# A change to a kernel

A Trainium2 kernel in raw Bass. Each change is traced through the code before it is run; then its result is given, and at the end why.

## The inputs

From the reference program:

~~~python
D_MODEL = 1024
BATCH = 1
SEQ = 1024
DEPTH = 1
DEC_BATCH = 8
DEC_SEQ = 8
PAST_LEN = 4096
PAGE_SIZE = 128
MLA_HEADS = 8
NOPE_DIM = 64
ROPE_DIM = 32
V_DIM = 64
Q_LORA = 384
KV_LORA = 256
MLA_WIDTH = MLA_HEADS * V_DIM
MLA_SCALE = (NOPE_DIM + ROPE_DIM) ** -0.5
ROPE_THETA = 10000.0
Q_BLOCK = 128
CONV_DIM = D_MODEL // 2
CONV_WIDTH = 3
MEM_LEN = 256
X_HEADS = 4
X_HEAD_DIM = 128
X_WIDTH = X_HEADS * X_HEAD_DIM
X_SCALE = X_HEAD_DIM ** -0.5
N_BRANCH = 3
NORM_EPS = 1e-6
DEEPNORM_ALPHA = (2 * DEPTH) ** 0.25
DEEPNORM_BETA = (8 * DEPTH) ** -0.25
NEG_INF = -1e30
SPLIT_SIZES = (Q_LORA, KV_LORA, ROPE_DIM, MLA_WIDTH,
               CONV_DIM, CONV_DIM, CONV_DIM, CONV_DIM,
               X_WIDTH, X_WIDTH, N_BRANCH * D_MODEL)
IN_COLS = int(sum(SPLIT_SIZES))
SPLIT_POINTS = tuple(int(v) for v in np.cumsum(SPLIT_SIZES)[:-1])
kernel_name = "hybrid_mla_shortconv_memxattn_step"
~~~

The reference program's inputs, by name, type and shape:

~~~text
x_prompt: float32 [1, 1024, 1024]
x_sample: float32 [8, 8, 1024]
mem_prompt: float32 [1, 256, 1024]
cache_ckv: float32 [1, 320, 128, 256]
cache_kr: float32 [1, 320, 128, 32]
cache_conv: float32 [1, 8, 2, 512]
cache_mem_k: float32 [1, 8, 256, 4, 128]
cache_mem_v: float32 [1, 8, 256, 4, 128]
page_table: int32 [8, 32]
w_in: float32 [1, 1024, 7328]
q_norm_g: float32 [1, 384]
kv_norm_g: float32 [1, 256]
w_uq: float32 [1, 384, 768]
w_uk: float32 [1, 256, 8, 64]
w_uv: float32 [1, 256, 8, 64]
conv_w: float32 [1, 3, 512]
w_mk: float32 [1, 1024, 512]
w_mv: float32 [1, 1024, 512]
w_p_mla: float32 [1, 512, 1024]
w_p_conv: float32 [1, 512, 1024]
w_p_x: float32 [1, 512, 1024]
w_o: float32 [1, 1024, 1024]
ln_g: float32 [1, 1024]
ln_b: float32 [1, 1024]
~~~

## The kernel

This version passes the check below. Parts that the changes do not touch are left out, as marked.

~~~python
from contextlib import ExitStack
import numpy as np
import concourse.bass as bass
from concourse import mybir
F32 = mybir.dt.float32
F32R = mybir.dt.float32r
I32 = mybir.dt.int32
ALU = mybir.AluOpType
ACT = mybir.ActivationFunctionType
AX = mybir.AxisListType.X
P = 128
BANK = 512
# ... lines 13 to 15 left out
SEQ, DECB, DECS, MEM = 1024, 8, 8, 256
CONV_W = 3
NS = DECB * DECS
T = SEQ + NS
NPT = SEQ // P
NT = NPT + 1
PAST, PAGE = 4096, 128
NPAGES = PAST // PAGE
H, NOPE, ROPE, VD = 8, 64, 32, 64
QK = NOPE + ROPE
HALF = ROPE // 2
QL, KVL = 384, 256
QT, CT = QL // P, KVL // P
MLAW, CONVD, XH, XD = H * VD, D // 2, 4, 128
XW = XH * XD
LAT = QL + KVL + ROPE
# ... lines 32 to 35 left out
NEG = -1e30
# ... lines 37 to 58 left out
    def __call__(self, name, shape, dt=F32):
# ... lines 60 to 65 left out
def project_latents(nc, ps, a, k, at):
# ... lines 67 to 76 left out
    k["uq"], k["ukv"] = m("p2_uq", [P, QT, H * QK]), m("p2_kv", [P, 2, CT, H * VD])
# ... lines 78 to 86 left out
    assert w_at + 4 * (2 * QT * H * QK + 4 * CT * H * VD) <= w_at + 8 * KT * LAT
    m = Map(nc, w_at)
    k["uqh"], k["uql"] = m("p2_uqh", [P, QT, H * QK], F32R), m("p2_uql", [P, QT, H * QK], F32R)
    k["kvh"], k["kvl"] = m("p2_kvh", [P, 2, CT, H * VD], F32R), m("p2_kvl", [P, 2, CT, H * VD], F32R)
# ... lines 91 to 96 left out
    krt, krs = m("p2_krt", [P, NT, ROPE]), m("p2_krs", [P, NT, ROPE])
    k["kr"] = m("p2_kr", [P, NT, ROPE])
# ... lines 99 to 108 left out
    def t_place(n):
        return (n % (NGR // 2)) // 2, n // (NGR // 2), slice(n % 2 * GW, (n % 2 + 1) * GW)
    w_in = a["w_in"][0]
    with ExitStack() as c:
# ... lines 113 to 118 left out
        blank = f32(wlq[:, KT - 1, 0:BANK])
# ... lines 120 to 130 left out
        def _(sp):
# ... lines 132 to 140 left out
            def t_store(n):
                z, _ = t_set(n)
                kt, pp, cols = t_place(n)
                cols = slice(pp * PW + cols.start, pp * PW + cols.stop)
# ... lines 145 to 147 left out
            def b_store(n):
                blk, part, pp = n // 4, n // 2 % 2, n % 2
                kh, th = ((0, 0), (1, 0), (1, 1))[blk]
                tiles = -((2 * pp + th + 1) * -PW // P)
                sp.wait_ge((xh_done, xl_done)[part], tiles)
                src = (xh, xl)[part][:, kh * KH:(kh + 1) * KH, (2 * pp + th) * PW:(2 * pp + th + 1) * PW]
# ... lines 154 to 202 left out
        def _(pe):
# ... lines 204 to 218 left out
            def latents(i, chunks):
                r, b = rows(i), 4 + 2 * (i % 2)
                tok = slice(i * P, i * P + r)
# ... lines 222 to 226 left out
                for t in chunks:
# ... lines 228 to 236 left out
                    for n, (out, x, w) in enumerate(products):
                        on = dict(start=(t == 0 and n == 0), stop=(t == KT - 1 and n == len(products) - 1),
                                  skip_group_check=(i == NT - 1))
# ... lines 240 to 267 left out
            for h in range(XH):
                for n, (t0, tn) in enumerate(PIECES):
# ... lines 270 to 272 left out
                    wc = slice(h * P, (h + 1) * P)
# ... lines 274 to 335 left out
        def _(dve):
# ... lines 337 to 342 left out
            def x_lo(i):
# ... lines 344 to 346 left out
                tok = slice(i * P, i * P + r)
# ... lines 348 to 350 left out
            def make(n):
# ... lines 352 to 356 left out
                elif n < 4:
# ... lines 358 to 424 left out
            for tt, r in ((slice(0, NPT), P), (slice(NPT, NT), NS)):
                dve.tensor_tensor(krt[0:r, tt], raw[0:r, tt], k["cos"][0:r, tt], ALU.mult)
                dve.tensor_tensor(krs[0:r, tt, 0:HALF], raw[0:r, tt, HALF:ROPE], k["sin"][0:r, tt, 0:HALF], ALU.mult)
                dve.tensor_tensor(krs[0:r, tt, HALF:ROPE], raw[0:r, tt, 0:HALF], k["sin"][0:r, tt, HALF:ROPE],
# ... lines 429 to 437 left out
        def _(pool):
            for u in range(NW):
                hi, lo, t = halves(u)
                pool.wait_ge(wh_done, u + 1)
                mine = slice(0, CUT if u < KT else XW)
# ... lines 443 to 449 left out
def key_ends(k, u):
    cols = slice(u // 4 * BANK, (u // 4 + 1) * BANK)
    _, _, kh, kl = k["split"]
    return k["kT"][:, u % 4, cols], kh[0:NOPE, 0, cols], kl[0:NOPE, 0, cols]
def key_bank(u):
    return 7 if u == 7 else 6
def keys_product(pe, ps, k, u):
    tokens = slice(u // 4 * BANK, (u // 4 + 1) * BANK)
    pair = slice(u % 4 * P, (u % 4 + 1) * P)
    for t in range(CT):
        for n, (w, x) in enumerate(((k["kvh"], k["gh"]), (k["kvl"], k["gh"]), (k["kvh"], k["gl"]))):
            last = pe.matmul(ps[:, key_bank(u), :], w[:, 0, t, pair], x[:, t, tokens],
                             start=(t == 0 and n == 0), stop=(t == CT - 1 and n == 2))
    last.then_inc(k["k_done"], 1)
def keep_keys(nc, ps, k, u):
    nc.scalar.wait_ge(k["k_done"], u + 1)
    return nc.scalar.activation(key_ends(k, u)[0], ps[:, key_bank(u), :], ACT.Copy).then_inc(k["k_kept"], 1)
def make_qkv(nc, ps, a, k, at, block):
    uqh, uql, kvh, kvl, kr, tok = k["uqh"], k["uql"], k["kvh"], k["kvl"], k["kr"], k["tok"]
    assert at <= k["qkv_at"] - 4 * (2 * QT * H * QK + 4 * CT * H * VD)
    ch = Map(nc, at)("p2_ch", [P, 2, QT, P], F32R)
    m = Map(nc, k["qkv_low"])
    t1, t2 = m("p2_t1", [P, H, ROPE]), m("p2_t2", [P, H, ROPE])
    cl = m("p2_cl", [P, 2, QT, P], F32R)
    assert m.at <= k["high"]
    gh, gl = k["gh"], Map(nc, k["qkv_at"])("p2_gl", [P, CT, SEQ], F32R)
    k["gl"] = gl
    m = Map(nc, k["qkv_at"] + 2 * 4 * 2 * (QT + CT) * P)
    qh, ql = m("p3_qh", [QK, 2, SEQ], F32R), m("p3_ql", [QK, 2, SEQ], F32R)
    kh, kl = m("p3_kh", [QK, 2, SEQ], F32R), m("p3_kl", [QK, 2, SEQ], F32R)
    k["split"] = qh, ql, kh, kl
    k["split_at"] = k["qkv_at"] + 2 * 4 * 2 * (QT + CT) * P
# ... lines 482 to 484 left out
    with ExitStack() as c:
# ... lines 486 to 489 left out
        q_kept, k_kept, v_kept = sem("q_kept"), sem("k_kept"), sem("v_kept")
        k |= {"k_done": k_done, "k_kept": k_kept, "v_kept": v_kept, "qkv_turned": turned}
# ... lines 492 to 495 left out
        def head_ends(n):
            part = HEAD_PARTS[n]
            cols = slice((part % 2) * BANK, (part % 2 + 1) * BANK)
            bank = (2, 3, 0, 1)[n]
            if part < 2:
                return ps[0:QK, bank, :], [qh[:, 0, cols]], [ql[:, 0, cols]]
            return (ps[0:ROPE, bank, :], [kh[NOPE:QK, s, cols] for s in range(2)],
                    [kl[NOPE:QK, s, cols] for s in range(2)])
# ... lines 504 to 513 left out
        def _(pe):
            def turn(p):
# ... lines 516 to 520 left out
                for t in range(QT + CT):
# ... lines 522 to 524 left out
                if i == NPT:
                    last = pe.transpose(ps[0:ROPE, 2 * s + 1, CT * P:CT * P + r], kr[0:r, i, :], k["ident"][0:r, 0:r])
                last.then_inc(turned, 1)
            def queries(p):
# ... lines 529 to 533 left out
                for half in range(2):
                    cols = slice(half * 4 * QK, (half + 1) * 4 * QK)
                    for t in range(QT):
# ... lines 537 to 542 left out
                        for n, (out, x, w) in enumerate(products):
                            last = pe.matmul(ps[0:out, (4 if p else 6) + half, 0:4 * QK], x, w[:, t, cols],
                                             start=(t == 0 and n == 0), stop=(t == QT - 1 and n == len(products) - 1),
                                             skip_group_check=(p == 0))
                last.then_inc(q_done, 1)
            def values(p):
# ... lines 549 to 552 left out
                tokens = slice((p - 1) * P, p * P)
                for t in range(CT):
                    for n, (x, w) in enumerate(((gh, kvh), (gh, kvl), (gl, kvh))):
                        last = pe.matmul(ps[:, 7, :], x[:, t, tokens], w[:, 1, t, :],
                                         start=(t == 0 and n == 0), stop=(t == CT - 1 and n == 2))
                last.then_inc(v_done, 1)
            def keys(u):
                if u:
                    pe.wait_ge(k_kept, u)
# ... lines 562 to 591 left out
        def _(act):
            def hi(p):
# ... lines 594 to 599 left out
                c1 = ps[:, 2 * s + 1, 0:CT * P].rearrange("p (t w) -> p t w", w=P)
# ... lines 601 to 603 left out
                else:
                    nc.scalar.activation(k["cnT"][:, :, :], c1[:, :, 0:r], ACT.Copy)
                    last = nc.scalar.activation(k["krT"][:, :], ps[0:ROPE, 2 * s + 1, CT * P:CT * P + r], ACT.Copy)
                last.then_inc(ch_done, 1)
            def keep_q(p):
# ... lines 609 to 611 left out
                if p == 0:
                    for half in range(2):
                        cols = slice(half * 4 * QK, (half + 1) * 4 * QK)
# ... lines 615 to 620 left out
                for half in range(2):
                    cols = slice(half * 4 * QK, (half + 1) * 4 * QK)
# ... lines 623 to 657 left out
        def _(dve):
            def lo(p):
# ... lines 660 to 664 left out
                c1 = ps[:, 2 * s + 1, 0:CT * P].rearrange("p (t w) -> p t w", w=P)
                low = cl[:, s, :, 0:r] if p else ch[:, s, :, NS:2 * NS]
                last = dve.tensor_tensor(low, c0[:, :, 0:r], f32(ch[:, s, :, 0:r]), ALU.subtract)
                if p:
                    tokens = slice((p - 1) * P, p * P)
                    last = dve.tensor_tensor(gl[:, :, tokens], c1, f32(gh[:, :, tokens]), ALU.subtract)
                last.then_inc(cl_done, 1)
            def rope(p):
                i = order[p]
                r = rows(i)
                if p == 0:
                    dve.wait_ge(q_low_kept, 1)
                    for half in range(2):
                        cols = slice(half * 4 * QK, (half + 1) * 4 * QK)
# ... lines 679 to 685 left out
                cos = k["cos"][0:r, i, :].unsqueeze(1).broadcast_to([r, H, ROPE])
                sin = k["sin"][0:r, i, :].unsqueeze(1).broadcast_to([r, H, ROPE])
                dve.tensor_tensor(t1[0:r], qr, cos, ALU.mult)
                dve.tensor_tensor(t2[0:r, :, 0:HALF], qr[:, :, HALF:ROPE], sin[:, :, 0:HALF], ALU.mult)
                dve.tensor_tensor(t2[0:r, :, HALF:ROPE], qr[:, :, 0:HALF], sin[:, :, HALF:ROPE], ALU.mult).then_inc(q_rope, 1)
# ... lines 691 to 715 left out
def prompt_attention(nc, ps, a, k, at, block):
# ... lines 717 to 720 left out
    qh, ql, kh, kl = k["split"]
    PR, PT, LAG = 8, 4, 3
    QB = 2 * P
    pr = m("p3_pr", [P, PR, SEQ])
    pt = m("p3_pt", [P, PT, BANK])
# ... lines 726 to 729 left out
    NB = len(blocks)
# ... lines 731 to 735 left out
    after = lambda n: n - (2, 2, 2, 3, 3, 2, 2, 3)[n % NPT]
    assert all(n_chunks(n) == 1 for n in range(NU) if n % NPT in (2, 3, 6, 7))
    def turns(g):
        h = g // 4 + 1
        return [("turn", h, part) for part in ((1,), (2, 3), (0,), ())[g % 4]] if g < NB and h < H else []
    PAIRS = [[((0, 0), (0, 1)), ((0, 2), (0, 3))], [((1, 0), (2, 0))], [((2, 1), (2, 2))], [((3, 0), (3, 1))]]
    def pairs(g):
        if not 0 <= g < NB:
# ... lines 744 to 749 left out
    for g in range(NB + LAG):
# ... lines 751 to 753 left out
    turn_no = {r: c for c, r in enumerate([r for g in range(NB) for r in turns(g)])}
    block_end = [place[("chunk", g, j)] + 1 for g, (_, j) in enumerate(blocks)]
    def members(item):
        _, g, m = item
        h, j = blocks[g]
        both = [(2 * m, 0), (2 * m, 1), (2 * m + 1, 0), (2 * m + 1, 1)]
        return both if m < j else [both[0], both[1], both[3]]
    with ExitStack() as c:
# ... lines 762 to 768 left out
        k_kept, v_kept = k["k_kept"], k["v_kept"]
# ... lines 770 to 774 left out
        def turn_ends(item):
            _, n, part = item
            cols = slice((part % 2) * BANK, (part % 2 + 1) * BANK)
            if part < 2:
                return ps[0:QK, 4 + place[item] % 2, :], qh[:, n % 2, cols], ql[:, n % 2, cols]
            raw = k["kT"][n % 2 * NOPE:(n % 2 + 1) * NOPE, n // 2, cols]
            return raw, kh[0:NOPE, n % 2, cols], kl[0:NOPE, n % 2, cols]
# ... lines 782 to 792 left out
        def _(pe):
# ... lines 794 to 813 left out
            def scores(n):
                h, i = units[n]
                s, b = h % 2, bank_of(n)
                if h and n % NPT == 0:
                    pe.wait_ge(lo_done, 4 * h - 1)
                elif h and n % NPT == 2:
                    pe.wait_ge(lo_done, 4 * h)
                if n >= 2:
                    pe.wait_ge(exped, after(n) + 1)
                elif n == 0:
                    pe.wait_ge(k["h_low"], len(HEAD_PARTS))
                    pe.wait_ge(k["first_low"], 2)
                q = slice(i * P, (i + 1) * P)
                for ck in range(i // 4 + 1):
                    k0, kn = ck * BANK, min(BANK, (i + 1) * P - ck * BANK)
                    for j, (x, w) in enumerate(((qh, kh), (qh, kl), (ql, kh))):
                        last = pe.matmul(ps[:, b + ck, 0:kn], x[:, s, q], w[:, s, k0:k0 + kn],
                                         start=(j == 0), stop=(j == 2))
                last.then_inc(scored, 1)
            def values(item):
                _, g, m = item
                h, j = blocks[g]
                c = chunk_no[item]
                wait_out(pe, item)
                if c == 0:
                    pe.wait_ge(k_kept, H)
                    pe.wait_ge(v_kept, NPT)
                if m == 0 and g >= 2:
                    pe.wait_ge(y_done, g - 1)
                on = dict(start=(m == 0), stop=(m == j))
                pe.matmul(ps[0:VD, 6 + g % 2, 0:QB], k["v"][:, 2 * m, h, :], pt[:, c % PT, 0:QB], **on)
                q0 = 0 if m < j else P
                last = pe.matmul(ps[VD:2 * VD, 6 + g % 2, q0:QB], k["v"][:, 2 * m + 1, h, :],
                                 pt[:, c % PT, QB:2 * QB - q0], **on)
                last.then_inc(valued, 1)
            behind = []
            for g in range(NB + LAG):
                if g < NB:
                    scores(2 * g)
                if not pairs(g - LAG):
                    scores(2 * g + 1)
                    for item in by_pe(g):
                        turn(item)
                if g == 0:
                    pe.wait_ge(k_kept, 6)
                    keys_product(pe, ps, k, 6)
                elif g == 1:
                    pe.wait_ge(v_kept, NPT)
                    keys_product(pe, ps, k, 7)
                for x, pair in enumerate(pairs(g - LAG)):
                    for item in pair:
                        turn_probs(item)
                    if x == 0 and g < NB:
                        scores(2 * g + 1)
                    if x == 0:
                        for item in by_pe(g):
                            turn(item)
                    for item in behind:
                        values(item)
                    behind = pair
            for item in behind:
                values(item)
        @block.scalar
        def _(act):
            def high(item):
                if item[2] < 2:
                    act.wait_ge(turned, place[item] + 1)
                else:
                    act.wait_ge(k_kept, H // 2 + item[1] // 2 + 1)
                if item[1] >= 2:
                    act.wait_ge(scored, (item[1] - 1) * NPT)
                src, hi, _ = turn_ends(item)
                nc.scalar.activation(hi, src, ACT.Copy).then_inc(hi_done, 1)
            def keep(item):
                c = chunk_no[item]
                act.wait_ge(turned, place[item] + 1)
                if c >= PT:
                    act.wait_ge(valued, c - PT + 1)
                src, dst = chunk_ends(item)
                nc.scalar.activation(dst, src, ACT.Copy).then_inc(pt_act, 1)
            def exp(n):
                w, b = (units[n][1] + 1) * P, bank_of(n)
                act.wait_ge(maxed, n + 1)
                if n >= PR:
                    act.wait_ge(turned, block_end[(n - PR) // 2])
                    act.wait_ge(recd, n - PR + 1)
                src = ps[:, b:b + n_chunks(n), :].rearrange("p b w -> p (b w)")
                nc.scalar.activation(pr[:, n % PR, 0:w], src[:, 0:w], ACT.Exp, bias=nmax[:, n % PR:n % PR + 1],
                                     accum_out=tot[:, n % PR:n % PR + 1]).then_inc(exped, 1)
            def keep_low(g):
                q0 = 0 if blocks[g][1] else P
                act.wait_ge(valued, chunk_no[("chunk", g, blocks[g][1])] + 1)
                if g >= 2:
                    act.wait_ge(y_done, g - 1)
                nc.scalar.activation(low[:, g % 2, q0:QB], ps[VD:2 * VD, 6 + g % 2, q0:QB], ACT.Copy).then_inc(low_done, 1)
            for g in range(NB + LAG + 1):
                mine = [item for item in chunks(g - LAG) if chunk_no[item] % 2 == 0]
                if 1 <= g <= NB and g != 2:
# ... lines 912 to 916 left out
                if g < NB:
# ... lines 918 to 927 left out
        def _(dve):
# ... lines 929 to 964 left out
            for g in range(NB + LAG + 1):
                mine = [item for item in chunks(g - LAG) if chunk_no[item] % 2 == 1]
                if 1 <= g <= NB:
                    recip(2 * g - 2)
                if g < NB:
# ... lines 970 to 972 left out
                if 1 <= g <= NB:
                    recip(2 * g - 1)
                if g < NB:
# ... lines 976 to 989 left out
G = NPAGES // 4
NG = DECB * G
S, LAG, AHEAD, NSC, IN_FLIGHT = 4, G, 6, G + 4, 4
# ... lines 993 to 995 left out
def decode_space(nc, k, at):
    e = {}
    m = Map(nc, at)
    e["qlat"], e["qrope"] = m("p5_qlat", [P, CT, DECB, H * DECS]), m("p5_qrope", [P, DECB, H * DECS])
    e["mask"] = m("p5_mask", [H * DECS, DECB, NS])
    e["rows"], e["rot_rows"] = m("p5_rows", [P, NR, 2], I32), m("p5_rot_rows", [P, NR], I32)
    e["row_in"] = m("p5_row_in", [P, 1])
    e["raw_r"] = m("p5_rawr", [P, RAWR, ROTK * ROPE])
# ... lines 1004 to 1010 left out
    e["q_rows"] = Map(nc, k["q_rows_at"])("p5_q_rows", [P, 2, KVL // 32, H * DECS])
# ... lines 1012 to 1014 left out
    e["kT"], e["rT"] = m("p5_kT", [P, 2 * S, 4, KVL // 32, 32]), m("p5_rT", [P, 2 * S, 4, 32])
    return e
KEYS_EARLY = (7, 11, 15, 19, 23, 27, 32, 32)
def key_slot(n):
    return (n + S) % (2 * S)
def raw_slot(h):
    return (h + NAT - 2) % NAT
def turn_key_group(dve, e, n):
    h, part = n // 2, slice(n % 2 * 4, n % 2 * 4 + 4)
# ... lines 1024 to 1026 left out
def turn_rotary(dve, e, n):
# ... lines 1028 to 1030 left out
    return dve.transpose(e["rT"][:, x:x + 2].rearrange("p x a w -> p (x a w)"),
                         e["raw_r"][:, r % RAWR, half * ROWK * ROPE:(half + 1) * ROWK * ROPE])
# ... lines 1033 to 1050 left out
def cross_prompt(nc, ps, a, k, at, e, clear_old, block):
# ... lines 1052 to 1054 left out
    wuk, qlat, qrope = k["ukv"][:, 0], e["qlat"], e["qrope"]
# ... lines 1056 to 1059 left out
    pr, pt = m("p4_pr", [P, PR, MEM]), m("p4_pt", [P, 2, MT, BANK])
# ... lines 1061 to 1066 left out
    assert m.at <= TOP - 4 * 2 * CT * H * VD
# ... lines 1068 to 1071 left out
    with ExitStack() as c:
# ... lines 1073 to 1085 left out
        e["prompt_y"], e["prompt_out"], e["prompt_units"] = y_kept, o_done, NU // 4
        @block.sync
        def _(sp):
# ... lines 1089 to 1096 left out
            for t in range(CT):
                for z in range(4):
                    sp.dma_start(k["q_kept"][:, :, 4 * t + z, :].rearrange("b r w -> r b w"),
                                 qlat[32 * z:32 * (z + 1), t, :, :]).then_inc(q_stored, 16)
            sp.wait_ge(q_stored, 16 * 4 * CT)
# ... lines 1102 to 1109 left out
        def _(pe):
# ... lines 1111 to 1133 left out
            for t in range(CT):
# ... lines 1135 to 1141 left out
            for t in range(CT):
# ... lines 1143 to 1157 left out
            def scores(n):
                i, h = units[n]
                if n >= 3:
                    pe.wait_ge(exped, n - 2)
                pe.matmul(ps[:, n % 3, 0:MEM], k["qx"][:, h, i * P:(i + 1) * P], kT[:, h, :],
                          start=True, stop=True).then_inc(scored, 1)
# ... lines 1164 to 1183 left out
            for n in range(NU + 6):
                if n < NU:
                    scores(n)
# ... lines 1187 to 1191 left out
        def _(act):
# ... lines 1193 to 1225 left out
            def keep_y(f):
                i, h = units[4 * f]
                act.wait_ge(o_done, f + 1)
                nc.scalar.activation(k["y_x"][:, h, i * P:i * P + BANK], ps[:, 5 + f % 2, :], ACT.Copy).then_inc(y_kept, 1)
# ... lines 1230 to 1237 left out
        def _(dve):
            by_seq = lambda x: x.rearrange("p b (h w) -> p h b w", w=DECS)
            def mem_low(z):
                dve.wait_ge(mh_done, z + 1)
                cols = slice(2 * z, 2 * z + 2)
# ... lines 1243 to 1254 left out
            for j in range(4):
                last = dve.tensor_copy(by_seq(qrope[j * ROPE:(j + 1) * ROPE]),
                                       q[NOPE:QK].rearrange("p h (b w) -> p h b w", w=DECS))
            last.then_inc(q_kept, 1)
            dve.wait_ge(uk_turned, 1)
            for z in range(2):
                for t in range(CT):
# ... lines 1262 to 1275 left out
            for t in range(CT):
                last = dve.tensor_copy(by_seq(qlat[:, t]),
                                       ps[:, LAT_BANK[t], :].rearrange("p (h b w) -> p h b w", b=DECB, w=DECS))
# ... lines 1279 to 1335 left out
def late_space(nc, k, e, at, dec_at):
# ... lines 1337 to 1342 left out
    assert m.at <= at + 4 * (2 * NT * ROPE + CT * NS + NS + KVL) == dec_at
# ... lines 1344 to 1354 left out
        lo = x_at + X_AT[blk, part] * X_BLOCK
        size = 4 * ROWK * KVL
        assert e["raw_r_end"] <= lo and lo + X_BLOCK <= e["end"] + NAT * size
        lo -= e["end"]
        slots = range(max(lo, 0) // size, (lo + X_BLOCK - 1) // size + 1)
        return 2 * max(max(h for h in range(NH) if raw_slot(h) == s) for s in slots) + 2
    late["x_free"] = x_free
    return late
def decode_attention(nc, ps, a, k, at, e, late, clear_old, block):
    R = H * DECS
    HK = BANK // 2
    NB = KVL // 32
    raw_c, raw_r, raw_in, raw_r_in = e["raw_c"], e["raw_r"], e["raw_in"], e["raw_r_in"]
    qlat, qrope, mask, wuv = e["qlat"], e["qrope"], e["mask"], k["ukv"][:, 1]
    q_rows, q_in = e["q_rows"], e["q_in"]
    kT, rT = e["kT"], e["rT"]
    m = Map(nc, at + 8 * S * P * (NB + 1))
    sc, zero = m("p5_sc", [P, NSC, HK]), m("p5_zero", [P, HK])
    sn = mask
    pt = m("p5_pt", [P, 2, 2, 2, P])
    ptn = m("p5_ptn", [NS, 2, R])
    gmax, nmax, mh = m("p5_gmax", [P, DECB, G + 2]), m("p5_nmax", [P, 2]), m("p5_mh", [P, 2])
    tots, tot, rec = m("p5_tots", [P, 2, G + 1]), m("p5_tot", [P, 2]), m("p5_rec", [P, 2])
    tlow, tsum = m("p5_tlow", [R, 2]), m("p5_tsum", [R, 2])
    on, pair_id = m("p5_on", [P, KVL]), m("p5_pair_id", [P, R])
    oT = m("p5_oT", [P, CT, H, NS])
    SIDE = 4
    def bank_at(n):
        return 4 if n // S == 1 else 0
    def probs_at(p):
        return 5 + p // 2 % 2, pt[:, p // 2 % 2]
    def acc(b):
        return 0 if b == DECB - 1 else 7
    assert m.at <= k["kv_at"]
    with ExitStack() as c:
        sem = lambda n: k["sem"]("p5_" + n)
        keys_done, scored, s_done = e["keys_done"], sem("scored"), sem("s_done")
        side_turned, side_kept, cleared = sem("side_turned"), sem("side_kept"), sem("cleared")
        upper, shifted, low_max, maxed, exped = (sem("upper"), sem("shifted"), sem("low_max"), sem("maxed"),
                                                 sem("exped"))
        tot_done, tot_shift, tot_sum, rec_low, recd = (sem("tot_done"), sem("tot_shift"), sem("tot_sum"),
                                                       sem("rec_low"), sem("recd"))
        p_turned, pt_done, pv_done = sem("p_turned"), sem("pt_done"), sem("pv_done")
        o_normed, o_turned, o_placed = sem("o_normed"), sem("o_turned"), sem("o_placed")
        rest_kept = sem("rest_kept")
# ... lines 1400 to 1406 stand in the diff
            body = flat[:, 0:(DECB - 1) * step].rearrange("p (b w) -> p b w", w=step)
            return body[:, :, 0:DECS], flat[:, (DECB - 1) * step:]
        @block.sync
        def _(sp):
            for b in range(2, DECB):
                sp.wait_ge(scored, (b - 1) * G // S)
                load_queries(sp, k, e, b)
                if b >= DECB - KV_EARLY:
                    x = b - (DECB - KV_EARLY)
                    sp.wait_ge(keys_done, NH - 9 + 3 * x)
                    load_mem(sp, a, late["kv"][:, x], x, k["kv_early"][x])
            mid = list(range(KV_EARLY, KV_EARLY + KV_MID))
            for blk, part in X_EARLY:
                if mid and late["x_free"](blk, part) >= NG - LAG:
                    sp.wait_ge(scored, NG // S)
                    for b in mid:
                        load_mem(sp, a, late["kv_mid"][:, b - KV_EARLY], b, k["kv_early"][b])
                    mid = []
                sp.wait_ge(pv_done, late["x_free"](blk, part))
                load_x(sp, k, late, blk, part)
        @block.tensor
        def _(pe):
            def turn_side(j):
                if j:
                    pe.wait_ge(side_kept, j)
                else:
                    pe.wait_ge(new_kept, 1)
                pe.wait_ge(exped, j * (G + 1) + 1)
                last = pe.transpose(ps[0:NS, SIDE, 0:R], sn[:, j, :], k["ident"][0:R, 0:R])
                if j == 1:
                    pe.wait_ge(cleared, 1)
                if 0 < j < DECB - 1:
                    last = turn_out(j - 1)
                last.then_inc(side_turned, 1)
            def turn_out(b):
                pe.wait_ge(o_normed, b + 1)
                for t in range(CT):
                    last = pe.matmul(ps[:, SIDE, (1 + t) * R:(2 + t) * R], on[:, t * P:(t + 1) * P], pair_id[:, :],
                                     start=True, stop=True)
                return last
            def scores(n, part):
                b = n // G
                x = key_slot(n)
                cols = lambda i, f: ps[f * R:(f + 1) * R, bank_at(n) + i, 0:S * 64].rearrange("p (x w a) -> p x a w", x=S, a=2)
                if 0 in part:
                    pe.wait_ge(q_in[b % 2], 64 * (b // 2 + 1))
                    if n == S:
                        pe.wait_ge(rest_kept, 1)
                    else:
                        pe.wait_ge(s_done, S if n == 2 * S else n)
                    pe.wait_ge(keys_done, n // 2 + 2)
                for d in part:
                    for f in range(2):
                        for i in range(4):
                            rows = slice(32 * i, 32 * (i + 1))
                            last = pe.matmul(cols(i, f), q_rows[rows, b % 2, d, :],
                                             kT[rows, x:x + S, 2 * f:2 * f + 2, d, :], start=(d == 0), stop=False,
                                             tile_position=(32 * i, f * R))
                if NB - 1 not in part:
                    return
                for f in range(2):
                    for i in range(4):
                        rows = slice(32 * i, 32 * (i + 1))
                        last = pe.matmul(cols(i, f), qrope[rows, b, :], rT[rows, x:x + S, 2 * f:2 * f + 2, :],
                                         start=False, stop=True, tile_position=(32 * i, f * R))
                last.then_inc(scored, 1)
            def new_scores(part):
                for b in range(DECB):
                    own = slice(b * DECS, (b + 1) * DECS)
                    ql, key = ((qlat[:, part, b, :], k["cnT"][:, part, own]) if part < CT else
                               (qrope[0:ROPE, b, :], k["krT"][:, own]))
                    last = pe.matmul(new[:, own], ql, key, start=(part == 0 and b == 0), stop=(part == CT),
                                     skip_group_check=True)
                if part == CT:
                    last.then_inc(new_scored, 1)
            def turn_probs(p):
                pe.wait_ge(exped, p // G * (G + 1) + 3 + p % G)
                if p >= 4:
                    pe.wait_ge(pt_done, p // 2 - 1)
                for w in range(4):
                    last = pe.transpose(ps[:, probs_at(p)[0], w * P:(w + 1) * P],
                                        sc[:, (p + w // 2) % NSC, w % 2:HK:2],
                                        k["ident"][:, :])
                last.then_inc(p_turned, 1)
            def values(n):
                b, g = n // G, n % G
                pe.wait_ge(pt_done, n // 2 + 1)
                to, held = acc(b), probs_at(n - n % 2)[1]
                if g == 0:
                    pe.wait_ge(side_kept, b + 1)
                    if 0 < b < DECB - 1:
                        pe.wait_ge(o_normed, b)
                for f in range(2):
                    for e in range(2):
                        last = pe.matmul(ps[e * R:(e + 1) * R, to, 0:KVL], held[:, n % 2, f, e * R:(e + 1) * R],
                                         raw_c[:, raw_slot(n // 2), 4 * (n % 2) + 2 * e + f, :], start=(g == 0 and f == 0),
                                         stop=(g == G - 1 and f == 1))
                    if g == 0 and f == 0:
                        for z in range(2):
                            own = slice(z * KVL // 2, (z + 1) * KVL // 2)
                            pe.matmul(ps[z * R:(z + 1) * R, to, own], ptn[:, b % 2, :], k["cn"][:, own], start=False,
                                      stop=False, tile_position=(0, z * R))
                last.then_inc(pv_done, 1)
            def pair(p):
                values(p)
                values(p + 1)
# ... lines 1513 to 1527 stand in the diff
                    turn_probs(0)
                elif p > 0 and p % G == 0:
                    scores(n, range(NB // 2))
                    turn_side(p // G)
                    turn_probs(p)
                    scores(n, range(NB // 2, NB))
                else:
                    scores(n, range(NB))
                if p >= 0:
                    turn_probs(p + 2)
                    pair(p)
                    if p % G == 0:
                        turn_probs(p + 4)
                    pair(p + 2)
            turn_side(DECB - 1)
            turn_probs(NG - G)
            for p in range(NG - G, NG, 2):
                if p + 2 < NG:
                    turn_probs(p + 2)
                pair(p)
                if p == NG - G:
                    pe.wait_ge(side_kept, DECB)
                    turn_out(DECB - 2).then_inc(o_turned, 1)
            pe.wait_ge(o_placed, 1)
            turn_out(DECB - 1).then_inc(o_turned, 1)
            pe.wait_ge(o_placed, 2)
            for h in range(H):
                for t in range(CT):
                    last = pe.matmul(ps[0:VD, 7, h * NS:(h + 1) * NS], wuv[:, t, h * VD:(h + 1) * VD], oT[:, t, h, :],
                                     start=(t == 0), stop=(t == CT - 1))
            last.then_inc(y_done, 1)
        def out_cols(b):
            src = ps[:, SIDE, R:(1 + CT) * R].rearrange("p (t h w) -> p t h w", h=H, w=DECS)
            return [(oT[:, t, :, b * DECS:(b + 1) * DECS], src[:, t]) for t in range(CT)]
        @block.scalar
        def _(act):
            def side(j):
                act.wait_ge(side_turned, j + 1)
                last = nc.scalar.activation(ptn[:, j % 2, :], ps[0:NS, SIDE, 0:R], ACT.Copy)
                if j:
                    for to, src in out_cols(j - 1):
                        last = nc.scalar.activation(to, src, ACT.Copy)
                last.then_inc(side_kept, 1)
            def probs(p):
                bank, held = probs_at(p)
                act.wait_ge(p_turned, p // 2 + 1)
                if p >= 4:
# ... lines 1575 to 1577 left out
            def exps(b, g):
# ... lines 1579 to 1581 left out
                r = R if g < 0 else P
# ... lines 1583 to 1591 left out
            act.wait_ge(prompt_out, e["prompt_units"])
            nc.scalar.activation(k["y_x"][:, h, i * P:i * P + BANK], ps[:, bank, :],
                                 ACT.Copy).then_inc(rest_kept, 1)
# ... lines 1595 to 1612 left out
        def _(dve):
            def keys(n):
                if n >= 2 * S:
                    dve.wait_ge(scored, (n - 2 * S) // S + 1)
# ... lines 1617 to 1619 left out
            def keys_at(n):
                if n <= S:
                    return ((2 * S, 2 * S + 2), (3 * S,))[n // S]
                return [x for x in (n + AHEAD, n + AHEAD + 2) if x < NG]
            def new_keys():
                dve.wait_ge(new_scored, 1)
                own = new.rearrange("p (b w) -> p b w", w=DECS)
                body, last = own_keys(sn)
                dve.tensor_tensor(body, own[:, 0:DECB - 1, :], body, ALU.add)
                dve.tensor_tensor(last, own[:, DECB - 1, :], last, ALU.add).then_inc(new_kept, 1)
                dve.wait_ge(new_kept, 1)
                dve.tensor_reduce(gmax[0:R, 0:DECB - 1, G], body, AX, ALU.max)
                dve.tensor_reduce(gmax[0:R, DECB - 1, G:G + 1], last, AX, ALU.max).then_inc(new_maxed, 1)
            def keep_scores(n):
                b, g = n // G, n % G
                dve.wait_ge(scored, n // S + 1)
# ... lines 1636 to 1638 left out
                src = ps[:, bank_at(n):bank_at(n) + 4, n % S * 64:(n % S + 1) * 64]
                dve.tensor_tensor_reduce(by_row(sc[:, n % NSC, :]), src, by_row(zero[:, :]), 1.0, -3e38, ALU.add, ALU.max,
                                         gmax[:, b, g:g + 1]).then_inc(s_done, 1)
                if g == G - 1:
# ... lines 1643 to 1648 left out
                    dve.tensor_reduce(mh[R:P, s:s + 1], gmax[R:P, b, 0:G], AX, ALU.max).then_inc(upper, 1)
# ... lines 1650 to 1652 left out
                    dve.tensor_copy(gmax[0:R, b, G + 1:G + 2], mh[R:P, s:s + 1]).then_inc(shifted, 1)
# ... lines 1654 to 1656 left out
                    elif b >= 2:
                        dve.wait_ge(exped, (b - 1) * (G + 1))
                    dve.tensor_reduce(nmax[0:R, s:s + 1], gmax[0:R, b, :], AX, ALU.max, negate=True).then_inc(low_max, 1)
                    dve.wait_ge(low_max, b + 1)
                    dve.tensor_copy(nmax[R:P, s:s + 1], nmax[0:R, s:s + 1]).then_inc(maxed, 1)
# ... lines 1662 to 1666 left out
            def total(b):
# ... lines 1668 to 1675 left out
                dve.tensor_copy(one(tlow, 0, R), one(tot, R, P)).then_inc(tot_shift, 1)
                dve.wait_ge(tot_shift, b + 1)
                dve.tensor_tensor(one(tsum, 0, R), one(tot, 0, R), one(tlow, 0, R), ALU.add).then_inc(tot_sum, 1)
                dve.wait_ge(tot_sum, b + 1)
                dve.reciprocal(one(rec, 0, R), one(tsum, 0, R)).then_inc(rec_low, 1)
                dve.wait_ge(rec_low, b + 1)
                dve.tensor_copy(one(rec, R, P), one(rec, 0, R)).then_inc(recd, 1)
            def side(j):
                dve.wait_ge(side_turned, j + 1)
                dve.tensor_copy(ptn[:, j % 2, :], ps[0:NS, SIDE, 0:R]).then_inc(side_kept, 1)
# ... lines 1686 to 1694 left out
            dve.wait_ge(prompt_out, e["prompt_units"])
            dve.wait_ge(k["stored"][1], 32)
            dve.memset(zero[:, :], 0.0)
            dve.tensor_copy(pair_id[0:R, :], k["ident"][0:R, 0:R])
            dve.tensor_copy(pair_id[R:P, :], k["ident"][R:P, R:P])
            dve.memset(tots[:, :, :], 0.0).then_inc(cleared, 1)
            dve.wait_ge(cleared, 1)
            for n in range(0, NG, S):
                p = n - LAG
                if p >= 0 and p % G == S:
                    total(p // G)
                early_keys = keys_at(n)[:1] if n > S else []
                for x in early_keys:
                    keys(x)
                for x in range(n, n + S):
# ... lines 1710 to 1727 left out
            for h in range(XH):
                dve.tensor_copy(q6[:, :, h, 0:DECS], k["qx_s"][:, h, :].rearrange("p (b s) -> p b s", s=DECS))
        @block.gpsimd
        def _(pool):
# ... lines 1732 to 1735 left out
            for n in range(0, NG, S):
                pool.wait_ge(scored, n // S + 1)
                fetch(n // 2 + 5)
                if n // S + RAWR + 1 < NR:
                    gather_rotary(nc, a, e, n // S + RAWR + 1)
# ... lines 1741 to 1759 left out
def merge_space(nc, k, at, late):
# ... lines 1761 to 1776 left out
    e["pd"] = [m(f"p7_pd{z}", [P, DECB, 2 + DECS]) for z in range(2)]
# ... lines 1778 to 1821 left out
def w_sum(dve, e, g, i):
# ... lines 1823 to 1830 left out
    elif i == S2:
# ... lines 1832 to 1835 left out
    elif i == S3:
# ... lines 1837 to 1853 left out
def cross_decode(nc, ps, a, k, at, e, block):
# ... lines 1855 to 1860 left out
    R = P // XH
# ... lines 1862 to 1875 left out
    with ExitStack() as c:
# ... lines 1877 to 1905 left out
        def _(pe):
# ... lines 1907 to 1916 left out
            def scores(b):
                pe.wait_ge(kt_low, b + 1)
                pe.wait_ge(kt_high, b + 1)
                if b:
                    pe.wait_ge(exped, b)
                for h in range(XH):
                    last = pe.matmul(ps[h * R:(h + 1) * R, 4, 0:MEM], q[:, b, h, :], kT[:, b % 2, h, :], start=True,
                                     stop=True, tile_position=(0, h * R))
                last.then_inc(scored, 1)
# ... lines 1926 to 1932 left out
            def values(b):
# ... lines 1934 to 1936 left out
                for j in range(MT):
                    for h in range(XH):
                        last = pe.matmul(ps[h * R:(h + 1) * R, 6, 0:XD], pt[:, b % 2, j, h * R:(h + 1) * R],
                                         kv(b)[:, 1, j, h * XD:(h + 1) * XD], start=(j == 0), stop=(j == MT - 1),
                                         tile_position=(0, h * R))
# ... lines 1942 to 1956 left out
            for r in range(DECB + 3):
                in_step(((r, turn), (r - 1, scores), (r - 2, turn_probs), (r - 3, values), (r - 4, turn_out)))
# ... lines 1959 to 1994 left out
        def _(dve):
# ... lines 1996 to 2019 left out
            def keep_y(b):
                dve.wait_ge(o_turned, b + 1)
                src = ps[:, 7, 0:P].rearrange("p (h w) -> p h w", w=R)
                dve.tensor_copy(k["y_x"][:, :, SEQ + b * DECS:SEQ + (b + 1) * DECS], src[:, :, 0:DECS]).then_inc(y_kept, 1)
# ... lines 2024 to 2038 left out
def merge(nc, ps, a, k, e, block):
# ... lines 2040 to 2067 left out
    g_two, b_two = t("p8_g_two", [P, BANK]), t("p8_b_two", [P, BANK])
# ... lines 2069 to 2071 left out
    two = [(slice(half * NS, (half + 1) * NS), slice(half * BANK, (half + 1) * BANK)) for half in range(2)]
# ... lines 2073 to 2083 left out
    STARTS = (A11, S1, A12)
    def banks(g, chain):
        lo = (2 * (g % 2), 4, 6)[chain]
        return slice(lo, lo + 2)
# ... lines 2088 to 2099 left out
    with ExitStack() as c:
# ... lines 2101 to 2125 left out
        def wait_slot(eng, g, o, second=0):
# ... lines 2127 to 2130 left out
            elif s < RST:
# ... lines 2132 to 2149 left out
        def _(sp):
# ... lines 2151 to 2228 left out
            for part, half in two:
                sp.dma_start(g_two[part, :], a["ln_g"][:, half].broadcast_to([NS, BANK])).then_inc(ln_in, 16)
                sp.dma_start(b_two[part, :], a["ln_b"][:, half].broadcast_to([NS, BANK])).then_inc(ln_in, 16)
            def r_dma(i):
                if i >= 2:
                    sp.wait_ge(h_done, i - 1)
                if i == NT - 1:
                    for part, half in two:
                        sp.dma_start(xr[part, i % 2, 0:BANK], x_src(i, "x_prompt", "x_sample")[:, half]
# ... lines 2238 to 2256 left out
            for part, half in two:
                sp.dma_start(x_src(NT - 1, "y_p", "y_s")[:, half], hb[part, (NT - 1) % 2, 0:BANK]
# ... lines 2259 to 2263 left out
        def _(pe):
            def product(g, i):
                q = NPROD * g + i
                if g == 0:
                    if i == A11:
                        pe.wait_ge(cross_conv, 1)
                    elif i == A12:
# ... lines 2271 to 2277 left out
                elif i == S1 and g:
                    pe.wait_ge(added[2], g)
                elif i == S2:
                    pe.wait_ge(kept[0], g + 1)
                elif i == A12 and g:
                    pe.wait_ge(added[0], g)
                elif i == S3:
                    pe.wait_ge(kept[2], g + 1)
                elif i == S4:
                    pe.wait_ge(kept[1], g + 1)
                elif i == A22:
# ... lines 2289 to 2293 left out
                for z in range(2):
                    for t in range(KH):
                        for n, (part, v) in enumerate(((0, xh), (0, xl), (1, xh))):
                            last = pe.matmul(ps[:, lo + z, 0:PW], w[:, q % NW, part, t, :], v[:, t, z * PW:(z + 1) * PW],
                                             start=(i in STARTS and t == 0 and n == 0), stop=(t == KH - 1 and n == 2),
                                             skip_group_check=(i not in STARTS))
# ... lines 2300 to 2305 left out
            for p in range(NJ):
# ... lines 2307 to 2310 left out
                for n, (t0, tn) in enumerate(PIECES):
# ... lines 2312 to 2315 left out
                    elif g == 4:
                        pe.wait_ge(added[2], NGRP)
                    elif g == 6:
                        pe.wait_ge(added[1], NGRP)
                        pe.wait_ge(c21_kept, NGRP)
                    elif g >= 8:
# ... lines 2322 to 2331 left out
            for i in range(NT):
# ... lines 2333 to 2335 left out
                elif i == 1:
# ... lines 2337 to 2351 left out
                for t in range(KT):
# ... lines 2353 to 2357 left out
                    mine = slice(i * P, i * P + r)
                    for q, (v, o) in enumerate(((mh[:, t, mine], oh), (mh[:, t, mine], ol), (ml[t][:, mine], oh))):
                        for half in range(2):
                            last = pe.matmul(ps[0:r, 2 * (i % 2) + half, :], v, o[t][:, half * BANK:(half + 1) * BANK],
# ... lines 2362 to 2364 left out
        def _(act):
# ... lines 2366 to 2385 left out
            def u_high(bi, j):
                if bi == 0:
                    act.wait_ge(prod_done, NQ1 - NPROD + S1 + 1)
                elif bi == 1:
# ... lines 2390 to 2404 left out
            for g in range(NGRP):
                for i in range(NPROD):
# ... lines 2407 to 2410 left out
                    elif i > 3:
# ... lines 2412 to 2445 left out
        def _(dve):
# ... lines 2447 to 2454 left out
            def finish(g, o):
# ... lines 2456 to 2475 left out
                elif kind == "b":
# ... lines 2477 to 2479 left out
                else:
# ... lines 2481 to 2485 left out
                    else:
# ... lines 2487 to 2489 left out
                        by_seq = lambda ap: ap.rearrange("p (b s) -> p b s", s=DECS)
                        last = dve.tensor_tensor(pd[tile][:, :, 2:2 + DECS], by_seq(v[:, 1, pn:PW]), by_seq(y[:, SEQ:T]),
                                                 ALU.mult)
                    last.then_inc(used, 1)
            def convolve(g, tile):
# ... lines 2495 to 2500 left out
                y_d = y[:, SEQ:T].rearrange("p (b s) -> p b s", s=DECS)
                for n in range(CONV_W):
                    tap = cw[:, n, j:j + 1]
                    for src, dst in ((x_p[:, n:n + SEQ], y[:, 0:SEQ]), (x_d[:, :, n:n + DECS], y_d)):
# ... lines 2505 to 2512 left out
                dve.tensor_copy(st[:, j, 2:2 + 2 * DECB].rearrange("p (b k) -> p b k", k=2), x_d[:, :, DECS:DECS + 2]
# ... lines 2514 to 2626 left out
            for i in range(NT):
# ... lines 2628 to 2630 left out
                width, g_w, b_w = (BANK, g_two, b_two) if last_tile else (D, g_b, b_b)
# ... lines 2632 to 2636 left out
                src = ps[0:r, 2 * s:2 * s + width // BANK, :].rearrange("p b w -> p (b w)")
# ... lines 2638 to 2640 left out
                for half in range(width // BANK):
                    last = dve.bn_stats(stats[0:r, s, half, :], h[:, half * BANK:(half + 1) * BANK])
# ... lines 2643 to 2659 left out
def hybrid_step(nc, a):
    with ExitStack() as c:
        ps = c.enter_context(nc.psum_tensor("ps", [P, 8, BANK], F32))
# ... lines 2663 to 2678 left out
        k["q_kept"] = nc.dram_tensor("q_kept", [DECB, 32, KVL // 32, H * DECS], F32).ap()
# ... lines 2680 to 2688 left out
        k["top"] = TOP - 4 * (QT * H * QK + 2 * CT * H * VD)
        attn = Map(nc, keep.at)
        k["cos"], k["sin"] = attn("cos", [P, NT, ROPE]), attn("sin", [P, NT, ROPE])
        k["cnT"], k["krT"], k["cn"] = attn("cnT", [P, CT, NS]), attn("krT", [ROPE, NS]), attn("cn", [NS, KVL])
# ... lines 2693 to 2700 left out
        k["gh"] = attn("gh", [P, CT, SEQ], F32R)
# ... lines 2702 to 2710 left out
        before = len(sems)
# ... lines 2712 to 2721 left out
def tables():
    pos = np.zeros((NT, P), np.float32)
    pos[:NPT] = np.arange(SEQ, dtype=np.float32).reshape(NPT, P)
    pos[NPT, :NS] = np.tile(PAST + np.arange(DECS, dtype=np.float32), DECB)
    freq = np.float32(10000.0) ** (-np.arange(HALF, dtype=np.float32) * np.float32(2.0 / ROPE))
# ... lines 2727 to 2732 left out
    new = np.full((H, DECS, DECB, DECB, DECS), NEG)
    for b in range(DECB):
        for s in range(DECS):
            new[:, s, b, b, :s + 1] = 0.0
    new = new.reshape(H * DECS, DECB, NS)
    row_in = (np.arange(P) % RPP)[:, None]
    return {"ident": np.eye(P), "cos": cos, "sin": sin, "causal": causal, "new_mask": new,
# ... lines 2740 to 2743 left out
_OUTS = [("y_p", (1, SEQ, D)), ("y_s", (DECB, DECS, D)), ("new_ckv_p", (1, 1, SEQ, KVL)),
         ("new_kr_p", (1, 1, SEQ, ROPE)), ("new_conv_p", (1, 1, 2, CONVD)), ("new_mem_k", (1, 1, MEM, XH, XD)),
         ("new_mem_v", (1, 1, MEM, XH, XD)), ("new_ckv_s", (1, DECB, DECS, KVL)),
         ("new_kr_s", (1, DECB, DECS, ROPE)), ("new_conv_s", (1, DECB, 2, CONVD))]
# ... lines 2748 to 2756 left out
    for name, shape in _OUTS:
# ... lines 2758 to 2761 left out
~~~

## The check

Each version is built for the chip and then run in the instruction-level simulator with its race detector on. The run must end, and the outputs must be finite and agree with the reference within bounds. A version can fail by a data race, a semaphore race, a deadlock, NaN or inf, wrong values, a read of memory that it has not written, or a refusal by the build. The simulator fills memory that was never written with NaN and refuses most reads of bytes that still belong to an earlier tile.

## Change 1, to the kernel above

~~~diff
--- before.py
+++ after.py
@@ -1400,7 +1400,7 @@
         y_done, q6_clear = sem("y_done"), sem("q6_clear")
         prompt_y, prompt_out = e["prompt_y"], e["prompt_out"]
         new_scored, new_kept, new_maxed = sem("new_scored"), sem("new_kept"), sem("new_maxed")
-        new = ps[0:R, bank_at(S), S * 64:S * 64 + NS]
+        new = ps[0:R, 3, S * 64:S * 64 + NS]
         def own_keys(x):
             step = NS + DECS
             flat = x.rearrange("p b w -> p (b w)")
@@ -1513,15 +1513,13 @@
             for n in range(0, NG, S):
                 p = n - LAG
                 if n == S:
-                    new_scores(CT)
-                if n == 0:
+                    pe.wait_ge(prompt_y, e["prompt_units"] - 1)
                     scores(n, range(3))
-                    pe.wait_ge(prompt_y, e["prompt_units"] - 1)
-                    pe.wait_ge(rest_kept, 1)
                     new_scores(0)
                     scores(n, range(3, 6))
                     new_scores(1)
                     scores(n, range(6, NB))
+                    new_scores(CT)
                 elif p == 0:
                     scores(n, range(NB))
                     turn_side(0)
~~~

### Trace

1. The hunks in order.
   - Hunk 1: `new` becomes `ps[0:R, 3, S * 64:S * 64 + NS]`. Before, its bank was `bank_at(S)`.
   - Hunk 2: the `n == 0` special case goes, with its `prompt_y` and `rest_kept` waits. The `n == S` trip now waits for `prompt_y`, then interleaves `scores(4, ...)` with `new_scores(0)` and `new_scores(1)`, and ends with `new_scores(CT)`.

2. Constants: `NPAGES` = 32, G = 8, NG = 64, S = 4, LAG = 8, R = 64, NS = 64, CT = 2, NB = 8. `bank_at(n)` gives 4 for n = 4..7 and 0 otherwise. Old `new` was bank 4, partitions 0..63, columns 256..319. New `new` has the same partitions and columns in bank 3.

3. First trips on the PE queue.
   - n = 0, p = -8: the branches `p == 0` and `p > 0` are false, so `scores(0, range(8))` runs and writes banks 0..3, columns 0..255, all partitions. `scored` becomes 1.
   - n = 4: scores(4, 0..2), new_scores(0), scores(4, 3..5), new_scores(1), scores(4, 6..7) with `scored` = 2, then new_scores(2) with `new_scored` = 1.
   - n = 8, p = 0: the `elif p == 0` branch, as before. Later trips are unchanged.

4. Does any group lose its accumulation bits? `new_scores(0)` at b = 0 has `start=True` and clears bank 3, quadrants 0 and 1. `scores(0)` is complete by then, since matmuls complete in program order. scores(4) has `start=(d == 0)` in banks 4..7 only. No start falls in bank 3 between new parts 0, 1 and 2, so the three parts add up. The next start in bank 3 is scores(8), after `new_scores(CT)`. Clearing removes bits, not data, and columns 256..319 are not written by it. The sums come out right.

5. Was a wait lost with the removed block? `rest_kept` still stands in `scores`: `if n == S: pe.wait_ge(rest_kept, 1)`, met when part 0 is present, ahead of every new_scores. `prompt_y` is waited for just before. The PSUM left over from the prompt block is therefore covered for banks 4..7 as far as those two semaphores go.

6. Can the new order deadlock? DVE's `new_keys` waits for `new_scored`, now behind scores(4). That needs `keys_done` at least 4, `rest_kept`, and `q_in[0]` at least 64. `keys_at(0)` starts at group 8, so groups 0..7 appear to be turned earlier. ACT gives `rest_kept` after `prompt_out`. The printed waits form no cycle; the position of the `new_keys` call is left out.

7. Who else touches bank 3 while new_scores writes it? After `scored` = 1, DVE runs `keep_scores(0)` to `keep_scores(3)`, each behind `dve.wait_ge(scored, n // S + 1)`, that is 1. Each reads `src = ps[:, bank_at(n):bank_at(n) + 4, ...]`: banks 0..3, all 128 partitions, columns 0..255. Bank 3 with quadrants 0 and 1 is included.

8. Is PE held until those reads end? The waits between scores(0) and new_scores(0) are `prompt_y`, `q_in[0]`, `rest_kept` and `keys_done` at 4. The read signals `s_done`, and `scores` waits for it only in its `else` arm; n = 4 takes the `rest_kept` arm. The first later wait is `s_done` at 8, before scores(8). Nothing orders PE's writes of `new` in bank 3 after the four DVE reads.

9. Do disjoint columns save it? The bytes are 0..255 against 256..319 in fp32 elements, so they do not overlap. The Trainium skill's PSUM page says a TensorE write and a VectorE read in one bank and 32-partition quadrant collide even at disjoint columns, with wrong data read, and that guarding must go by bank and quadrant. Only 24 score matmuls separate the `scored` increment from the new write, and they carry no dependence on DVE. In the old version PE touched only banks 4..7 in this window, so the two sides were apart.

10. Second bank 3 meeting: `new_keys` reads bank 3 while scores(8) writes it? scores(8) waits for `s_done` = 8. The maximum at g = 7 reads `gmax[0:R, b, :]`, including column G from `new_keys`, which suggests that `new_keys` precedes that maximum. The call itself is left out, so this one stays secondary.

11. Weighing: sums, bits and waits for termination look sound. The fault is the unordered same-bank access between `new_scores(0)` and `keep_scores(0..3)`, first met in the n = 4 trip. The remaining doubt is whether the detector judges by bank or by bytes. The forecast is a data race in the form of a PSUM bank conflict.

Verdict before the run: it fails with a data race (chance of passing: 19 in 100).

### Result

The version failed with a data race.

~~~text
PsumBankConflict: PSUM bank conflict (core 0): PE WRITE(ps) and the earlier DVE READ(ps) both use PSUM bank 3, partitions 0-31, and nothing orders them: the earlier instruction is DVE instruction #655 and engine PE is only synchronized with DVE instructions through #644.
Prior Instruction I-7981 : DVE TENSOR_TENSOR_REDUCE_ADD_MAX wait:S[p5_scored]>=1 out=[dt.float32@p5_sc_5780_set+768:[[3072, 128], [1, 256]], dt.float32@p5_gmax_5784_set+3:[[80, 128], [1, 1]]] in=[dt.float32@ps_set+192:[[4096, 128], [512, 4], [1, 64]], dt.float32@p5_zero_5781_set:[[256, 128], [1, 256]], -300000000000000000000000000000000000000, 1] isa_opcode=174 verify=True op_name=TENSOR_TENSOR_REDUCE_ADD_MAX rd1_en=True subdim=0 shape=CustomDveShape.TTSS imm2=0.0 row=1 perf_max=0 stateful=False 
Current Instruction I-5955 :  PE Matmult out=[dt.float32@ps_set+1792:[[4096, 64], [1, 8]]] in=[dt.float32@cnT_58_set:[[128, 128], [1, 8]], dt.float32@p5_qlat_4706_set:[[1024, 128], [1, 64]]] start_tensor_calc=True stop_tensor_calc=False tile_size=(128, 64) tile_position=(0, 0) 
~~~

## Trying a fix

Steps 7 to 9 found this. DVE instruction #655 is a `keep_scores` read from bank 3 column 192; PE knows DVE only through #644. PE's write at +1792, bank 3 column 256, is `new_scores(0)`. It needs `s_done` at S first. Step 10's unproved order of `scores(8)` gets `new_kept`.

~~~diff
--- before.py
+++ after.py
@@ -1516,4 +1516,5 @@
                     pe.wait_ge(prompt_y, e["prompt_units"] - 1)
                     scores(n, range(3))
+                    pe.wait_ge(s_done, S)
                     new_scores(0)
                     scores(n, range(3, 6))
@@ -1522,4 +1523,5 @@
                     new_scores(CT)
                 elif p == 0:
+                    pe.wait_ge(new_kept, 1)
                     scores(n, range(NB))
                     turn_side(0)
~~~

`s_done` at 4 means that all four reads of banks 0 to 3 have ended; they need only `scored` at 1, so no cycle forms unless `new_keys` comes before them, which is unlikely because the old `scores(4)` wrote its bank. `new_kept` is needed by group 7's maximum anyway, so waiting for it before `scores(8)` should not deadlock. The left-out position of `new_keys` is the main doubt. Chance of passing: 86 in 100.

The patched version passed the check.

The run bears out the `s_done` wait as a cure. It was not run on a chip. It gives up overlap of `new_scores(0)` and later PE work with `keep_scores(0)` to `keep_scores(3)`. "they need only `scored` at 1" guesses at lines left out of `keep_scores`; that `new_keys` comes later is also a guess. The `new_kept` wait closes an order that `scores(8)` otherwise lacks if `new_keys` follows `keep_scores(3)`; no run tested it alone.

## Why change 1 failed

The deciding rule is in the message and in the PSUM page of the Trainium skill: accesses by two engines to one bank and 32-partition quadrant must be ordered, even at disjoint columns. Before the change `new` lay in bank 4, while `keep_scores(0)` to `keep_scores(3)` read banks 0 to 3. By the PSUM page, if the accesses overlap on a chip, the run ends with error 1004 and the colliding read mostly gets wrong data.

The trace in hindsight. The trace's forecast was right. Steps 7 and 8 decided it: bank 3 read after `scored` = 1, and no `s_done` wait at n = 4.

Step 8, "The first later wait is `s_done` at 8", and step 10, "scores(8) waits for `s_done` = 8", are false: `S if n == 2 * S else n` gives 4. In step 10's second meeting `s_done` thus guards the read only if `new_keys` comes before `keep_scores(3)` on DVE, and the call of `new_keys` is left out. The first run does not settle it; the patched version orders that read by waiting for `new_kept` before `scores(8)`.

Step 9, "they carry no dependence on DVE", is false: the matmuls wait for `keys_done` and read `kT`, which DVE fills. That dependence does not reach the reads in question, as the message shows.

Step 7, "Each reads" with "columns 0..255", is false for a single call: each `keep_scores` reads 64 columns per bank, and the four together cover 0..255. The conflict is unaffected.

Step 6 also rested on that left-out call.

To carry over. When a PSUM target moves to another bank, list every other engine's reads and writes of that bank and quadrant in the window and find the wait that orders each one; disjoint columns do not help. Evaluate special-case arms such as `if n == S` and `S if n == 2 * S else n` with real numbers.
